# A change to a kernel

A Trainium2 kernel in Tile for eight cores. Each change is traced through the code before it is run; then its result is given, and at the end why.

## The inputs

From the reference program:

~~~python
D_MODEL = 2048
BATCH = 1
SEQ = 512
DEPTH = 1
CONV_WIDTH = D_MODEL // 2
CONV_KERNEL = 31
SSM_WIDTH = D_MODEL // 2
SSM_GROUP = 16
SSM_GROUPS = SSM_WIDTH // SSM_GROUP
SSM_STATE = 64
N_BRANCHES = 2
IN_WIDTH = 2 * CONV_WIDTH + SSM_WIDTH + N_BRANCHES * D_MODEL
PEER_HEADS = 8
PEER_KEYS = 128
PEER_EXPERTS = PEER_KEYS * PEER_KEYS
PEER_QDIM = 256
PEER_HALF = PEER_QDIM // 2
PEER_TOPK = 16
PEER_TOKEN_BLOCK = 128
RMS_EPS = 1e-6
LN_EPS = 1e-5
DT_MIN = 1e-3
DT_MAX = 1e-1
kernel_name = "hybrid_conv_s5_peer_block"
~~~

The reference program's inputs, by name, type and shape, before any split over the cores:

~~~text
x: bfloat16 [1, 512, 2048]
norm_mix: bfloat16 [1, 2048]
w_in: bfloat16 [1, 2048, 7168]
b_gate: bfloat16 [1, 4096]
conv_w_dw: bfloat16 [1, 31, 1024]
conv_b_dw: bfloat16 [1, 1024]
conv_ln_g: bfloat16 [1, 1024]
conv_ln_b: bfloat16 [1, 1024]
conv_w_out: bfloat16 [1, 1024, 2048]
ssm_a_re: bfloat16 [1, 64, 64]
ssm_a_im: bfloat16 [1, 64, 64]
ssm_log_dt: bfloat16 [1, 64]
ssm_b_re: bfloat16 [1, 64, 64, 16]
ssm_b_im: bfloat16 [1, 64, 64, 16]
ssm_c_re: bfloat16 [1, 64, 16, 64]
ssm_c_im: bfloat16 [1, 64, 16, 64]
ssm_d: bfloat16 [1, 1024]
ssm_w_val: bfloat16 [1, 1024, 2048]
ssm_w_gate: bfloat16 [1, 1024, 2048]
w_out: bfloat16 [1, 2048, 2048]
norm_ffn: bfloat16 [1, 2048]
peer_w_q: bfloat16 [1, 2048, 2048]
peer_sub_keys: bfloat16 [1, 8, 2, 128, 128]
peer_u: bfloat16 [1, 16384, 2048]
peer_v: bfloat16 [1, 16384, 2048]
norm_final: bfloat16 [2048]
~~~

## The kernel

This version passes the check below. Parts that the changes do not touch are left out, as marked.

~~~python
import math
import concourse.bass as bass
import concourse.tile as tile
from concourse import mybir
F32 = mybir.dt.float32
BF = mybir.dt.bfloat16
I32 = mybir.dt.int32
ALU = mybir.AluOpType
ACTF = mybir.ActivationFunctionType
AX = mybir.AxisListType
ALL = ("core_a", "core_b", "hbm")
GROUPS = [list(range(8))]
def input_shard_spec():
    c2 = (None, None, ALL)
    c1 = (None, ALL)
    return {
        "conv_w_dw": c2,
        "conv_b_dw": c1,
        "conv_ln_g": c1,
        "conv_ln_b": c1,
        "conv_w_out": c2,
        "ssm_a_re": (None, ALL, None),
# ... lines 23 to 36 left out
def kernel(tc, ins, outs):
# ... lines 38 to 42 left out
    with st:
        big = st.enter_context(tc.tile_pool(name="big", bufs=1))
        cst = st.enter_context(tc.tile_pool(name="cst", bufs=1))
        wk = st.enter_context(tc.tile_pool(name="wk", bufs=1))
        ps = st.enter_context(tc.tile_pool(name="ps", bufs=1, space=bass.MemoryType.PSUM))
        def B(name, shape, dt, off):
            return big.tile(shape, dt, name=name, offset=off)
        def acc(dt=F32, shape=None):
            return ps.tile(shape or [128, 512], dt, name="acc", tag="acc", bufs=4)
        def sd(dt=F32, shape=None):
            return ps.tile(shape or [128, 512], dt, name="sd", tag="sd", bufs=2)
        def tpb(shape, dt=BF):
            return ps.tile(shape, dt, name="tpb", tag="tpb", bufs=2)
        def work(dt=F32, shape=None):
            return wk.tile(shape or [128, 512], dt, name="work", tag="work", bufs=6)
        def ag(o, i, pattern="R p f -> S p R f", rearr=False):
            with tc.collective(replica_groups=GROUPS, shared_outs=[o], sems=1) as cc:
                (recv,) = cc.sems
                kw = {"rearrange": pattern} if rearr else {"repeat": pattern}
                inc = cc.remote_dma_broadcast_einops(o, i, remote_sem=recv, **kw)
                cc.wait_inc(recv, inc, acquire=[o])
        ET = mybir.EngineType
        st.enter_context(tc.manual_schedule(engines={ET.PE, ET.DVE, ET.Activation}))
        V, S, T, G = nc.vector, nc.scalar, nc.tensor, nc.gpsimd
        dz = B("dz", [128, 512], BF, 18432)
        V.memset(dz[:], 0.0)
        identb = cst.tile([128, 128], BF, name="identb")
        identf = cst.tile([128, 128], F32, name="identf")
        onesf = cst.tile([128, 128], F32, name="onesf")
        G.memset(identf[:], 1.0)
        G.affine_select(out=identf[:], in_=identf[:], pattern=[[-1, 128]], compare_op=ALU.is_equal,
                        fill=0.0, base=0, channel_multiplier=1)
# ... lines 75 to 82 left out
        w_in_v = ins["w_in"][0].rearrange("(k p) n -> p k n", p=128)
        def load_x(dc):
            nc.sync.dma_start(out=x_sb[:, :, dc * 512:(dc + 1) * 512], in_=xv[:, :, dc * 512:(dc + 1) * 512])
        def load_w(o, n, b0, hh):
            nc.sync.dma_start(out=w_in[:, hh * 8:hh * 8 + 8, o:o + n],
                              in_=w_in_v[:, hh * 8:hh * 8 + 8, bass.ds(pid * n + b0, n)])
        a_raw = cst.tile([8, 2, 64], BF, name="a_raw")
        ldt = cst.tile([8, 1], BF, name="ldt")
# ... lines 91 to 93 left out
        braw = cst.tile([128, 2, 4, 16], BF, name="braw")
        for i, nm in enumerate(("ssm_b_re", "ssm_b_im")):
            nc.gpsimd.dma_start(out=braw[:, i], in_=ins[nm][0].rearrange("(P g) n h -> (g n) P h", g=2))
        vr1 = cst.tile([16, 128], BF, name="vr1")
# ... lines 98 to 106 left out
        vr = cst.tile([33, 128], BF, name="vr")
# ... lines 108 to 112 left out
        vr2 = cst.tile([6, 128], BF, name="vr2")
        gff = cst.tile([1, 256], BF, name="gff")
# ... lines 115 to 118 left out
        craw = cst.tile([128, 2, 64], BF, name="craw")
# ... lines 120 to 132 left out
        kraw = cst.tile([128, 2, 128], BF, name="kraw")
# ... lines 134 to 138 left out
        iok = cst.tile([128, 64], F32, name="iok")
        G.iota(iok[:], pattern=[[1, 64]], base=0, channel_multiplier=0, allow_small_or_imprecise_dtypes=True)
        glu = cst.tile([128, 544], BF, name="glu")
        G.memset(glu[:, 0:30], 0.0)
        npow = 9
        XB = B("XB", [128, 2, 8, 4, 32], BF, 0)
        XC = B("XC", [128, 2, npow, 4, 32], BF, 4096)
# ... lines 146 to 149 left out
        I4 = cst.tile([128, 32], BF, name="I4")
        for j in range(4):
            G.tensor_copy(I4[32 * j:32 * j + 32, :], identb[32 * j:32 * j + 32, 32 * j:32 * j + 32])
        wv = cst.tile([128, 8, 4], F32, name="wv")
# ... lines 154 to 157 left out
        def run(*chains):
            for i in range(max(len(c) for c in chains)):
                for c in chains:
                    if i < len(c):
                        c[i]()
        def rsqrt_steps(dst, src, n):
            hx = wk.tile([128, n], F32, name="hx", tag="hx", bufs=2)
            ti = wk.tile([128, n], I32, name="ti", tag="ti", bufs=2)
            yv = wk.tile([128, n], F32, name="yv", tag="yv", bufs=2)
# ... lines 167 to 178 left out
            ]
        def rsqrt(dst, src, n):
            run(rsqrt_steps(dst, src, n))
        pend = []
        def rep_fin():
            r, p = pend.pop(0)
            V.tensor_copy(r[:], p[:])
        def rep_dg(v4):
            dg = work()
            for tt in range(4):
                V.tensor_scalar(dg[:, tt * 128:(tt + 1) * 128], identf[:], v4[:, tt:tt + 1], None, op0=ALU.mult)
            return dg
        def rep_mm(dg, dst=None):
            p = sd()
            T.matmul(p[:], onesf[:], dg[:], start=True, stop=True)
            r = dst if dst is not None else work()
            pend.append((r, p))
            return r
        def rep_rows(v4, dst=None, fin=True):
            r = rep_mm(rep_dg(v4), dst)
            if fin:
                rep_fin()
            return r
        vec = cst.tile([128, 64], F32, name="vec")
# ... lines 203 to 206 left out
        ss = cst.tile([128, 4, 4], F32, name="ss")
        rs = cst.tile([128, 4], F32, name="rs")
        for a in range(4):
            G.tensor_copy(xo[:, :, a * 64:(a + 1) * 64], x_sb[:, :, bass.ds(pid * 64 + a * 512, 64)])
        rrep = cst.tile([128, 512], F32, name="rrep")
        DG = B("DG", [128, 8, 4, 32], BF, 151552)
        pa = acc()
        def x_T(dc):
            for k in range(dc * 4, dc * 4 + 4):
                tp = tpb([128, 512])
                for tt in range(4):
                    T.transpose(tp[:, tt * 128:(tt + 1) * 128], x_sb[:, tt, k * 128:(k + 1) * 128], identb[:])
                V.tensor_scalar(xgT[:, k, :], tp[:], vec[:, k:k + 1], None, op0=ALU.mult)
        def x_sq(dc):
            for tt in range(4):
                junk = wk.tile([128, 512], BF, name="junk", tag="junk", bufs=1)
                S.activation(junk[:], x_sb[:, tt, dc * 512:(dc + 1) * 512], ACTF.Square, accum_out=ss[:, tt, dc:dc + 1])
        def mm_in(p, o, k0, k1):
            for k in range(k0, k1):
                T.matmul(p[:], w_in[:, k, o:o + 128], xgT[:, k, :], start=(k == 0), stop=(k == 15))
        MAGIC = 12582912.0
        TWO_PI = 6.2831850
# ... lines 229 to 232 left out
        dt8 = cst.tile([8, 1], F32, name="dt8")
# ... lines 234 to 244 left out
        ldA = cst.tile([8, 4, 2, 64], F32, name="ldA")
# ... lines 246 to 253 left out
        mk = cst.tile([128, 4, npow], F32, name="mk")
        ang = B("ang", [128, 588], F32, 15872)
        rnd = B("rnd", [128, 588], F32, 73728)
        turn = cst.tile([128, 4], F32, name="turn")
        turn8 = cst.tile([128, 4], F32, name="turn8")
        t8r = cst.tile([128, 4], F32, name="t8r")
# ... lines 260 to 264 left out
        la = cst.tile([128, 4, 4], F32, name="la")
# ... lines 266 to 270 left out
        M_, A_, S_ = ALU.mult, ALU.add, ALU.subtract
        iok9 = iok[:, 0:npow].unsqueeze(1).broadcast_to([128, 4, npow])
        hs = cst.tile([128, 8, 4], F32, name="hs")
# ... lines 274 to 289 left out
        dg0 = rep_dg(rs)
        S.activation(mk[:], mk[:], ACTF.Exp)
        V.tensor_tensor(ang[:, 76:332].rearrange("p (a b) -> p a b", a=4), turn8[:].unsqueeze(2).broadcast_to([128, 4, 64]),
                        iok[:].unsqueeze(1).broadcast_to([128, 4, 64]), op=ALU.mult)
        mm_in(pa, 0, 12, 16)
        pg = acc()
        mm_in(pg, 128, 0, 16)
        V.tensor_scalar(ang[:, 332:588], ang[:, 76:332], 0.25, None, op0=ALU.add)
        V.tensor_scalar(rnd[:], ang[:], MAGIC, MAGIC, op0=ALU.add, op1=ALU.subtract)
        V.tensor_tensor(ang[:], ang[:], rnd[:], op=ALU.subtract)
        S.activation(ang[:], ang[:], ACTF.Sin, scale=TWO_PI)
        sk = ang[:, 0:36].rearrange("p (a b) -> p a b", a=4)
        ck = ang[:, 36:72].rearrange("p (a b) -> p a b", a=4)
# ... lines 303 to 306 left out
        wkr = cst.tile([128, 4, 8], F32, name="wkr")
        wki = cst.tile([128, 4, 8], F32, name="wki")
        t8 = cst.tile([128, 4, 8], F32, name="t8")
        t8b = cst.tile([128, 4, 8], F32, name="t8b")
        frb = hs[:, 2].unsqueeze(2).broadcast_to([128, 4, 8])
        fib = hs[:, 3].unsqueeze(2).broadcast_to([128, 4, 8])
        rep_fin()
        ga = work()
        gg = work()
        V.tensor_tensor(gg[:], pg[:], rrep[:], op=ALU.mult)
        S.activation(gg[:], gg[:], ACTF.Sigmoid)
        V.tensor_tensor(ga[:], pa[:], rrep[:], op=ALU.mult)
        run([
# ... lines 320 to 341 left out
        crd = cst.tile([128, 2, 2, 64], BF, name="crd")
        G.tensor_copy(crd[:], craw[:].unsqueeze(2).broadcast_to([128, 2, 2, 64]))
        pu = acc()
        mm_in(pu, 256, 0, 10)
        pgs = [acc(), acc(), acc(), sd()]
        for j in range(4):
            for P in range(4):
                T.matmul(pgs[P][32 * j:32 * j + 32, :], identb[32 * P:32 * P + 32, 32 * P:32 * P + 32],
                         glu[32 * P:32 * P + 32, 27 + j:539 + j], start=True, stop=True, tile_position=(32 * P, 32 * j))
        pct = sd(BF, [128, 2, 128])
        for i in range(2):
            T.transpose(pct[:, i], crd[:, i].rearrange("p d n -> p (d n)"), identb[:])
        mm_in(pu, 256, 10, 16)
        for P in range(4):
            (S.copy if P % 2 else V.tensor_copy)(G4[:, P, 28:540], pgs[P][:])
        run([
            lambda: tt_(wkr[:], ck[:, :, 0:8], frb, op=M_),
# ... lines 359 to 365 left out
        cm = cst.tile([128, 2, 4, 16], F32, name="cm")
        for g2 in range(2):
            V.tensor_copy(cm[g2 * 64:(g2 + 1) * 64],
                          pct[g2 * 64:(g2 + 1) * 64].rearrange("p i (P g h) -> p i P g h", g=2, h=16)[:, :, :, g2, :])
        tq = [B(f"tq{i}", [128, npow, 4, 16], F32, 65536 + i * 2304 if i < 3 else 76288) for i in range(4)]
        def cplx(d, nk, ar, ai, b, neg_im):
            ar, ai = (v.rearrange("p P k -> p k P").unsqueeze(3).broadcast_to([128, nk, 4, 16]) for v in (ar, ai))
# ... lines 373 to 377 left out
            c0, c1 = slice(0, 16), slice(16, 32)
            G.tensor_tensor(d[h0, 0, :, :, c0], tA[h0], tB[h0], op=ALU.subtract)
            def im(hp, hc):
                if neg_im:
                    V.scalar_tensor_tensor(d[hp, 1, :, :, hc], tC[hp], -1.0, tD[hp], op0=ALU.mult, op1=ALU.subtract)
                else:
                    V.tensor_tensor(d[hp, 1, :, :, hc], tC[hp], tD[hp], op=ALU.add)
            return [
                lambda: V.tensor_tensor(tC, ar, bi, op=ALU.mult),
                lambda: V.tensor_tensor(tD, ai, br, op=ALU.mult),
                lambda: im(h0, c0),
                lambda: im(h1, c1),
                lambda: V.tensor_tensor(d[h1, 0, :, :, c1], tA[h1], tB[h1], op=ALU.subtract),
            ]
        run(cplx(XB, 8, wkr[:], wki[:], braw, False))
        xcs = cplx(XC, 9, ck, sk, cm, True)
        r8 = B("r8", [128, 2, 4, 64], F32, 18432)
        G.memset(r8[:], 1.0)
# ... lines 396 to 398 left out
        KT = B("KT", [128, 8, 128], BF, 13824)
        G.memset(KT[:].rearrange("p a b -> p (a b)").bitcast(F32), 0.0)
        pc = acc()
        for m in range(8):
            for P in range(4):
                T.matmul(pc[32 * P:32 * P + 32, :], DG[:, m, P, :], G4[:, P, 4 * m:4 * m + 512],
                         start=(m == 0), stop=(m == 7), tile_position=(0, 32 * P), skip_group_check=True)
        y = B("y", [128, 512], F32, 149504)
        S.activation(y[:], pc[:], ACTF.Identity, bias=vec[:, 47:48])
        ysq = wk.tile([128, 512], BF, name="ysq", tag="junk", bufs=1)
        S.activation(ysq[:], y[:], ACTF.Square)
        yb = wk.tile([128, 512], BF, name="yb", tag="m", bufs=2)
        V.tensor_copy(yb[:], y[:])
        ujm = cst.tile([128, 8, 64], BF, name="ujm")
# ... lines 413 to 415 left out
        def gate_mm(i, k0=0, k1=16, p=None):
            if p is None:
                p = acc()
            mm_in(p, 384 + i * 128, k0, k1)
            return p
        def gate_fin(i, p):
            gt = work()
            V.tensor_tensor(gt[:], p[:], rrep[:], op=ALU.mult)
            S.activation(sg[:, i], gt[:], ACTF.Sigmoid, bias=vec[:, 51 + i:52 + i])
        g0 = gate_mm(0, 0, 8)
        pst = sd(shape=[128, 2, 4])
        onesb = cst.tile([128, 1], BF, name="onesb")
        G.memset(onesb[:], 1.0)
        for i, src in enumerate((yb, ysq)):
            for tt in range(4):
                T.matmul(pst[:, i, tt:tt + 1], src[:, tt * 128:(tt + 1) * 128], onesb[:], start=True, stop=True)
        stl = cst.tile([128, 8], F32, name="stl")
        V.tensor_copy(stl[:], pst[:].rearrange("p a b -> p (a b)"))
        run(xcs)
        sta = cst.tile([128, 8, 8], F32, name="sta")
        ag(sta[:], stl[:])
        XBT = B("XBT", [128, 2, 8, 128], BF, 9728)
        for comp in range(2):
            for kh in range(2):
                tp = tpb([128, 4, 128])
                for k4 in range(4):
                    T.transpose(tp[:, k4], XB[:, comp, kh * 4 + k4].rearrange("p a b -> p (a b)"), identb[:])
                S.copy(XBT[:, comp, kh * 4:kh * 4 + 4, :], tp[:])
        gate_mm(0, 8, 11, g0)
        tpv3 = tpb([128, 10])
        T.transpose(tpv3[:, 0:6], vr2[:], identb[0:6, 0:6])
        for h in range(2):
            T.transpose(tpv3[:, 6 + 2 * h:7 + 2 * h], gff[:, h:256:2], identb[0:1, 0:1])
        S.copy(vec[:, 49:55], tpv3[:, 0:6])
        S.copy(vec[:, 55:57], tpv3[:, 6:10:2])
        dsk = cst.tile([128, 128], BF, name="dsk")
        G.tensor_scalar(dsk[:], identf[:], vec[:, 50:51], None, op0=ALU.mult)
        pxs = [acc(shape=[128, 2, 64]), acc(shape=[128, 2, 64]), sd(shape=[128, 2, 64]), sd(shape=[128, 2, 64])]
        for comp in range(2):
            for j in range(8):
                for P in range(4):
                    T.matmul(pxs[P][:, comp, :], XBT[32 * P:32 * P + 32, comp, 7 - j, :], ujm[32 * P:32 * P + 32, j, :],
                             start=(j == 0), stop=(j == 7), tile_position=(32 * P, 0), skip_group_check=True)
        xr = B("xr", [128, 2, 512], BF, 147456)
        for j in range(2):
            tp = tpb([128, 512])
            for tt in range(4):
                T.transpose(tp[:, tt * 128:(tt + 1) * 128], xo[:, tt, j:256:2], identb[:])
            S.copy(xr[:, j], tp[:])
        gate_mm(0, 11, 16, g0)
        pk = sd(shape=[128, 8, 32])
        for P in range(4):
            for comp in range(2):
# ... lines 469 to 471 left out
        for P in range(4):
            S.copy(KT[32 * P:32 * P + 32, :, 32 * P:32 * P + 32], pk[32 * P:32 * P + 32])
        ta = work(shape=[128, 2, 4, 64])
        tb = work(shape=[128, 2, 4, 64])
        xt = work(shape=[128, 2, 4, 64])
        wst = work(shape=[128, 2, 4, 64])
        sts = cst.tile([128, 8], F32, name="sts")
        m2 = cst.tile([128, 3, 4], F32, name="m2")
        def rot(dst, src, P):
            tt_(ta[:, :, P] if dst else tb[:, :, P], pxs[P][:], src[:, P].unsqueeze(1).broadcast_to([128, 2, 64]), op=M_)
        rots = [(lambda d=d, c=c, P=P: rot(d, c, P)) for P in range(4) for d, c in ((1, cosb), (0, sinb))]
        run(rots)
        tt_(xt[:, 0], ta[:, 0], tb[:, 1], op=A_)
        tt_(xt[:, 1], ta[:, 1], tb[:, 0], op=S_)
        spv = cst.tile([128, 2, 4, 68], BF, name="spv")
        G.memset(spv[:, :, :, 0:1], 0.0)
        ta2 = work(shape=[128, 2, 4, 64])
        tb2 = work(shape=[128, 2, 4, 64])
        run([
            lambda: V.tensor_tensor_scan(wst[:].rearrange("p a b c -> p (a b c)"), r8[:].rearrange("p a b c -> p (a b c)"),
                                         xt[:].rearrange("p a b c -> p (a b c)"), 0.0, op0=ALU.mult, op1=ALU.add),
            lambda: tt_(ta2[:, 0], wst[:, 0], cosb, op=M_),
            lambda: tt_(tb2[:, 0], wst[:, 0], sinb, op=M_),
# ... lines 495 to 498 left out
        ], [
            lambda: V.tensor_reduce(sts[:], sta[:].rearrange("p r f -> p f r"), axis=AX.X, op=ALU.add),
            lambda: V.scalar_tensor_tensor(m2[:, 1], sts[:, 0:4], 1.0 / 1024 ** 2, sts[:, 0:4], op0=M_, op1=M_),
            lambda: V.scalar_tensor_tensor(m2[:, 2], sts[:, 4:8], 1.0 / 1024, m2[:, 1], op0=M_, op1=S_),
# ... lines 503 to 509 left out
        g1 = gate_mm(1, 0, 8)
        py = sd(shape=[128, 8, 64])
        for k in range(8):
            T.matmul(py[:, k:8, :], KT[:, k, :], ujm[:, 0:8 - k, :], start=(k == 0), stop=False)
        for P in range(4):
            for j in range(8):
                for comp in range(2):
                    T.matmul(py[32 * P:32 * P + 32, j, :], XC[:, comp, j + 1, P, :], spv[:, comp, P, 0:64],
                             start=False, stop=False,
                             tile_position=(0, 32 * P), skip_group_check=True)
        T.matmul(py[:], dsk[:], ujm[:], start=False, stop=True)
        z = cst.tile([128, 512], BF, name="z")
        S.activation(z[:].rearrange("p (c j) -> p j c", j=8), py[:], ACTF.Gelu_apprx_tanh)
        zT = B("zT", [128, 8, 512], BF, 126976 + 8192)
        ag(zT[:], z[:])
        rl = rep_mm(dgl)
        rep_fin()
        ml = rep_mm(dgm)
        V.tensor_tensor(y[:], y[:], rl[:], op=ALU.mult)
        V.tensor_tensor(y[:], y[:], pend.pop(0)[1][:], op=ALU.add)
        ys = cst.tile([128, 512], BF, name="ys")
        S.activation(ys[:], y[:], ACTF.Silu, scale=vec[:, 48:49], bias=vec[:, 49:50])
        ysT = B("ysT", [128, 8, 512], BF, 126976)
        ag(ysT[:], ys[:])
        keysT = cst.tile([128, 2, 128], F32, name="keysT")
        tpk = tpb([128, 2, 128])
        for c in range(2):
            T.transpose(tpk[:, c], kraw[:, c], identb[:])
        S.copy(keysT[:], tpk[:])
        gate_mm(1, 8, 16, g1)
        gate_fin(1, g1)
        ioi = cst.tile([128, 128], I32, name="ioi")
        G.iota(ioi[:], pattern=[[1, 128]], base=0, channel_multiplier=0)
        codes = cst.tile([128, 50], I32, name="codes")
# ... lines 544 to 548 left out
        io16 = cst.tile([128, 16], BF, name="io16")
        G.tensor_copy(io16[:], ioi[:, 0:16])
        ohio = cst.tile([128, 128, 8], BF, name="ohio")
# ... lines 552 to 554 left out
        G.affine_select(out=selT[:], in_=selT[:], pattern=[[-1, 896]], compare_op=ALU.is_equal,
                        fill=0.0, base=384, channel_multiplier=1)
        sel = cst.tile([128, 4, 32], BF, name="sel")
        for tt in range(4):
            G.tensor_copy(sel[:, tt], selT[:, bass.ds(pid * 32 + (384 - 128 * (tt % 2)), 32)])
        UT = []
        uv = ins["peer_u"][0].rearrange("(l m i) (a x) -> a i l m x", m=4, i=32, a=4)
        raws = []
        for l2 in range(8):
            raw = B(f"uraw{l2}", [128, 2, 4, 512], BF, 65536 + (l2 % 2) * 8192)
            for a in range(4):
                nc.sync.dma_start(out=raw[32 * a:32 * a + 32].rearrange("p l m x -> p (l m) x"),
                                  in_=uv[a, :, 2 * l2:2 * l2 + 2].rearrange("i l m x -> i (l m) x"))
            raws.append(raw)
        def u_steps():
            for l in range(16):
                ut = B(f"ut{l}", [128, 8, 128, 2], BF, l * 4096)
                UT.append(ut)
                V.transpose(ut[:].rearrange("p b e s -> p (b e s)").bitcast(F32).rearrange("p (b m i) -> p m b i", b=8, m=4),
                            raws[l // 2][:, l % 2].rearrange("p m x -> p (m x)").bitcast(F32).rearrange(
                                "p (m b q) -> p m b q", m=4, b=8))
                yield
        ugen = u_steps()
        def fill(n):
            for _ in range(n):
                next(ugen, None)
        fill(2)
        def br(i, zz, j):
            p = acc()
            for k in range(8):
                T.matmul(p[:], wb3[:, i, k, j * 128:(j + 1) * 128], zz[:, k, :], start=(k == 0), stop=(k == 7))
            return p
        mTs = []
        for j in range(2):
            pgt = br(2, zT, j)
            sgt = work()
            S.activation(sgt[:], pgt[:], ACTF.Sigmoid)
            V.tensor_tensor(sgt[:], sgt[:], sg[:, 2 + j], op=ALU.mult)
            pv = br(1, zT, j)
            V.tensor_tensor(sgt[:], pv[:], sgt[:], op=ALU.mult)
            pb = br(0, ysT, j)
            t0 = work()
            V.tensor_tensor(t0[:], pb[:], sg[:, j], op=ALU.mult)
            m = wk.tile([128, 512], BF, name="m", tag="m", bufs=2)
            V.tensor_tensor(m[:], t0[:], sgt[:], op=ALU.add)
            mT = B(f"mT{j}", [128, 8, 512], BF, 110592 + j * 8192)
            ag(mT[:], m[:])
            mTs.append(mT)
            if j == 0:
                g3 = gate_mm(3)
                gate_fin(3, g3)
            fill(3)
        px1 = [acc(), acc()]
        for j in range(2):
            T.matmul(px1[j][:], identb[:], xr[:, j], start=True, stop=False)
        def out_mm(jj, j):
            for r in range(8):
                T.matmul(px1[j][:], w_out[:, 2 * r + jj, j:256:2], mTs[jj][:, r, :],
                         start=False, stop=(jj == 1 and r == 7))
        out_mm(0, 0)
        out_mm(0, 1)
        x1T = B("x1T", [128, 2, 512], F32, 151552)
        x1gT = [B(f"x1gT{j}", [128, 8, 512], BF, 126976 + j * 8192) for j in range(2)]
        st2a = cst.tile([128, 8, 8], F32, name="st2a")
        st2 = cst.tile([128, 8], F32, name="st2")
        with tc.collective(replica_groups=GROUPS, shared_outs=[x1gT[0][:], x1gT[1][:], st2a[:]], sems=3) as cc:
            incs = []
            sqs = []
            def send(o, i):
                incs.append(cc.remote_dma_broadcast_einops(o, i, remote_sem=cc.sems[len(incs)], repeat="R p f -> S p R f"))
            for j in range(2):
                out_mm(1, j)
                x1g = wk.tile([128, 512], BF, name="x1g", tag="m", bufs=2)
                V.tensor_scalar(x1g[:], px1[j][:], vec[:, 55 + j:56 + j], None, op0=ALU.mult)
                send(x1gT[j][:], x1g[:])
                sq = work(BF)
                S.activation(sq[:], px1[j][:], ACTF.Square)
                sqs.append(sq)
                S.copy(x1T[:, j], px1[j][:])
            pst2 = sd(shape=[128, 2, 4])
            for j in range(2):
                for tt in range(4):
                    T.matmul(pst2[:, j, tt:tt + 1], sqs[j][:, tt * 128:(tt + 1) * 128], onesb[:], start=True, stop=True)
            V.tensor_copy(st2[:], pst2[:].rearrange("p a b -> p (a b)"))
            send(st2a[:], st2[:])
            for j, o in enumerate((x1gT[0][:], x1gT[1][:], st2a[:])):
                cc.wait_inc(cc.sems[j], incs[j], acquire=[o])
        x1tok = cst.tile([128, 4, 256], F32, name="x1tok")
        for tt in range(4):
            tp = sd(shape=[128, 256])
            for j in range(2):
                T.transpose(tp[:, j * 128:(j + 1) * 128], x1T[:, j, tt * 128:(tt + 1) * 128], identf[:])
            S.copy(x1tok[:, tt].rearrange("p (q s) -> p s q", s=2), tp[:].rearrange("p (s q) -> p s q", s=2))
        fill(3)
        pq = [acc(), acc()]
        def q_mm(jj, c):
            for r in range(8):
                T.matmul(pq[c][:], w_q[:, 2 * r + jj, c * 128:(c + 1) * 128], x1gT[jj][:, r, :],
                         start=(jj == 0 and r == 0), stop=(jj == 1 and r == 7))
        q_mm(0, 0)
        q_mm(0, 1)
        rs2 = cst.tile([128, 4], F32, name="rs2")
        V.tensor_reduce(rs2[:], st2a[:].rearrange("p r (a b) -> p b r a", a=2), axis=AX.XY, op=ALU.add)
        V.tensor_scalar(rs2[:], rs2[:], 1.0 / 2048, 1e-6, op0=ALU.mult, op1=ALU.add)
        rsqrt(rs2[:], rs2[:], 4)
        rrep2 = cst.tile([128, 512], F32, name="rrep2")
        qT = B("qT", [128, 2, 512], F32, 122880)
        for c in range(2):
            q_mm(1, c)
            (S.copy if c == 0 else V.tensor_copy)(qT[:, c], pq[c][:])
        dg2 = rep_dg(rs2)
        sS = B("sS", [128, 4, 2, 128], F32, 143360)
        W = B("W", [128, 16, 512], BF, 81920)
        def u_mm(l):
            p = acc()
            for jj in range(2):
                for r in range(8):
                    T.matmul(p[:], UT[l][:, r, :, jj], x1gT[jj][:, r, :],
                             start=(jj == 0 and r == 0), stop=(jj == 1 and r == 7))
            return p
        def u_fin(l, p):
            t = work()
            V.tensor_tensor(t[:], p[:], rrep2[:], op=ALU.mult)
            S.activation(W[:, l], t[:], ACTF.Gelu_apprx_tanh)
        pus = [u_mm(0)]
        rep_mm(dg2, rrep2)
        rep_fin()
        pss = [sd(shape=[128, 2, 2, 128]) for _ in range(2)]
        for c in range(2):
            for tt in range(4):
                T.matmul(pss[tt // 2][:, tt % 2, c], qT[:, c, tt * 128:(tt + 1) * 128], keysT[:, c, :], start=True, stop=True)
        for tt in range(4):
            V.tensor_scalar(sS[:, tt], pss[tt // 2][:, tt % 2], rs2[:, tt:tt + 1], None, op0=ALU.mult)
        for l in range(1, 4):
            pus.append(u_mm(l))
        done = [0]
        def u_pop():
            u_fin(done[0], pus[done[0]])
            done[0] += 1
        def u_push():
            pus.append(u_mm(len(pus)))
        def u_next():
            u_pop()
            u_push()
        u_next()
        fill(1)
        sI = sS[:].bitcast(I32).rearrange("p a c n -> p (a c) n")
        V.scalar_tensor_tensor(sI, sI, -128, ioi[:].unsqueeze(1).broadcast_to([128, 8, 128]),
                               op0=ALU.bitwise_and, op1=ALU.bitwise_or)
        top = cst.tile([128, 4, 2, 16], F32, name="top")
        for tt in range(4):
            for c in range(2):
                V.max(top[:, tt, c, 0:8], sS[:, tt, c])
                s2 = wk.tile([128, 128], F32, name="s2", tag="s2", bufs=2)
                V.match_replace(s2[:], top[:, tt, c, 0:8], sS[:, tt, c], -3.0e38)
# ... lines 710 to 713 left out
        idi = cst.tile([128, 4, 2, 16], I32, name="idi")
        V.tensor_scalar(idi[:], top[:].bitcast(I32), 127, None, op0=ALU.bitwise_and)
        idf = cst.tile([128, 4, 2, 16], BF, name="idf")
        V.tensor_copy(idf[:], idi[:])
        cand = cst.tile([128, 4, 50], F32, name="cand")
        o = 0
        for a, na, nb in segs:
            V.tensor_tensor(cand[:, :, o:o + na * nb].rearrange("p t (a b) -> p t a b", a=na),
                            top[:, :, 0, a:a + na].unsqueeze(3).broadcast_to([128, 4, na, nb]),
                            top[:, :, 1, 0:nb].unsqueeze(2).broadcast_to([128, 4, na, nb]), op=ALU.add)
            o += na * nb
        cI = cand[:].bitcast(I32)
        V.scalar_tensor_tensor(cI, cI, -256, codes[:].unsqueeze(1).broadcast_to([128, 4, 50]),
                               op0=ALU.bitwise_and, op1=ALU.bitwise_or)
        best = cst.tile([128, 4, 16], F32, name="best")
        for tt in range(4):
            V.max(best[:, tt, 0:8], cand[:, tt])
            c2 = wk.tile([128, 50], F32, name="c2", tag="c2", bufs=2)
# ... lines 732 to 735 left out
        ab = cst.tile([128, 2, 4, 16], I32, name="ab")
# ... lines 737 to 739 left out
        abf = cst.tile([128, 2, 4, 16], BF, name="abf")
        V.tensor_copy(abf[:], ab[:])
        negm = cst.tile([128, 4], F32, name="negm")
        V.tensor_scalar(negm[:], best[:, :, 0], -1.0, None, op0=ALU.mult)
        ex = cst.tile([128, 4, 16], F32, name="ex")
        zz = cst.tile([128, 4], F32, name="zz")
        for tt in range(4):
            S.activation(ex[:, tt], best[:, tt], ACTF.Exp, bias=negm[:, tt:tt + 1], accum_out=zz[:, tt:tt + 1])
        V.reciprocal(zz[:], zz[:])
        pl = cst.tile([128, 4, 3, 16], BF, name="pl")
        V.tensor_tensor(pl[:, :, 2], ex[:], zz[:].unsqueeze(2).broadcast_to([128, 4, 16]), op=ALU.mult)
        for c in range(2):
# ... lines 752 to 756 left out
            red = wk.tile([128, 4, 16], F32, name="red", tag="red", bufs=1)
            V.tensor_reduce(red[:], eqv, axis=AX.X, op=ALU.add)
            V.tensor_copy(pl[:, :, c], red[:])
            if c == 0:
                fill(1)
                u_next()
        rec = B("rec", [128, 8, 192], BF, 147456)
        ag(rec[:], pl[:].rearrange("p a b c -> p (a b c)"))
        fill(32)
        u_next()
        u_pop()
        u_pop()
        vv = ins["peer_v"][0].rearrange("(l p) d -> l p d", p=128)
        VT = [B(f"vt{l}", [128, 2048], BF, l * 4096 if l < 12 else 65536 + (l - 12) * 4096) for l in range(16)]
        psel = sd(shape=[128, 3, 64])
        recT = B("recT", [128, 12, 8, 16], BF, 150528)
        V.tensor_copy(recT[:], rec[:].rearrange("p h (t k) -> p t h k", k=16))
        for l in range(12, 16):
            V.memset(VT[l][:, 0:1], 0.0)
        for l in range(16):
            nc.sync.dma_start(out=VT[l][:], in_=vv[l])
        for q in range(3):
            for tt in range(4):
                hh = tt // 2
                T.matmul(psel[:, q, hh * 32:hh * 32 + 32], recT[:, tt * 3 + q].rearrange("p h k -> p (h k)"), sel[:, tt],
                         start=(tt % 2 == 0), stop=(tt % 2 == 1))
        idxT = cst.tile([128, 3, 64], BF, name="idxT")
        V.tensor_copy(idxT[:], psel[:])
        Gs = [B(f"Gs{hh}", [128, 8, 16, 32], BF, 98304 + hh * 8192) for hh in range(2)]
        Gr = [B(f"Gr{hh}", [128, 8, 16, 32], BF, 143360 + hh * 8192) for hh in range(2)]
        ohs = {}
        def oh_make(jc):
            oa = B(f"oa{jc}", [128, 128, 8], BF, 114688 + (jc % 2) * 2048)
            ob = B(f"ob{jc}", [128, 128, 8], BF, 114688 + 4096 + (jc % 2) * 2048)
            ia, ib, wt = (idxT[:, i, jc * 8:jc * 8 + 8].unsqueeze(1).broadcast_to([128, 128, 8]) for i in range(3))
            V.tensor_tensor(ob[:], ohio[:], ib, op=ALU.is_equal)
            V.tensor_tensor(oa[:], ohio[:], ia, op=ALU.is_equal)
            V.tensor_tensor(oa[:], oa[:], wt, op=ALU.mult)
            ohs[jc] = (oa, ob)
        def oh_mul(jc):
            oa, ob = ohs.pop(jc)
            for h in range(2):
                p = sd(shape=[128, 4, 128])
                for j in range(4):
                    T.matmul(p[:, j], ob[:, :, h * 4 + j], oa[:, :, h * 4 + j], start=True, stop=True)
                j0 = jc % 4 * 8 + h * 4
                S.copy(Gs[jc // 4][:].rearrange("p s l j -> p j (s l)")[:, j0:j0 + 4, :], p[:])
        def g_ag(hh):
            ag(Gr[hh][:].rearrange("p s l j -> p s (l j)"), Gs[hh][:].rearrange("p s l j -> p s (l j)"),
               "R p S f -> S p R f", rearr=True)
        def w_mul(l0, l1, hh):
            wl = W[:, l0:l1, hh * 256:hh * 256 + 256].rearrange("p l (r j) -> p l r j", r=8)
            V.tensor_tensor(wl, wl, Gr[hh][:, :, l0:l1, :].rearrange("p r l j -> p l r j"), op=ALU.mult)
        u_push()
        oh_make(0)
        oh_make(1)
        oh_mul(0)
        oh_mul(1)
        u_push()
        u_pop()
        oh_make(2)
        oh_make(3)
        oh_mul(2)
        oh_mul(3)
        g_ag(0)
        u_push()
        u_pop()
        oh_make(4)
        oh_make(5)
        u_pop()
        oh_mul(4)
        oh_mul(5)
        u_push()
        oh_make(6)
        oh_make(7)
        u_pop()
        oh_mul(6)
        oh_mul(7)
        g_ag(1)
        u_push()
        u_pop()
        u_push()
        w_mul(0, 4, 0)
        w_mul(4, 8, 0)
        u_pop()
        w_mul(8, 12, 0)
        u_pop()
        w_mul(12, 15, 0)
        u_pop()
        w_mul(15, 16, 0)
        for l in range(0, 16, 4):
            w_mul(l, l + 4, 1)
        gfo = cst.tile([128, 256], BF, name="gfo")
        nc.sync.dma_start(out=gfo[:].rearrange("p (a c) -> p a c", a=4), in_=ins["norm_final"].rearrange("(a r c) -> r a c", r=8, c=64)[bass.ds(pid, 1), :, :].broadcast_to([128, 4, 64]))
        ov = out[0].rearrange("(t p) d -> t p d", p=128)
        fs = cst.tile([128, 4], F32, name="fs")
        def post(tt):
            sm = wk.tile([128, 256], F32, name="sm", tag="sm", bufs=1)
            rcv = rcvs[tt]
            if tt < 3:
                V.tensor_reduce(sm[:], rcv[:].rearrange("p r f -> p f r"), axis=AX.X, op=ALU.add)
                V.tensor_tensor(sm[:], sm[:], x1tok[:, tt], op=ALU.add)
            else:
                p = sd(shape=[128, 256])
                for r in range(8):
                    T.matmul(p[:], identb[:], rcv[:, r, :], start=(r == 0), stop=(r == 7))
                V.tensor_tensor(sm[:], p[:], x1tok[:, tt], op=ALU.add)
            x2 = wk.tile([128, 258], BF, name="x2", tag="x2", bufs=2)
            V.tensor_tensor(x2[:, 0:256], sm[:], gfo[:], op=ALU.mult)
            jk = work(shape=[128, 256])
            sq2 = wk.tile([128, 1], F32, name="sq2", tag="sq2", bufs=2)
            S.activation(jk[:], sm[:], ACTF.Square, accum_out=sq2[:])
            V.tensor_copy(x2[:, 256:257], sq2[:])
            V.tensor_tensor(x2[:, 257:258], sq2[:], x2[:, 256:257], op=ALU.subtract)
            fin = B(f"fin{tt}", [128, 8, 258], BF, 126976 + tt * 4128)
            ag(fin[:], x2[:])
            rf = wk.tile([128, 1], F32, name="rf", tag="rf", bufs=2)
            V.tensor_reduce(rf[:], fin[:, :, 256:258], axis=AX.XY, op=ALU.add)
            V.tensor_scalar(rf[:], rf[:], 1.0 / 2048, 1e-6, op0=ALU.mult, op1=ALU.add)
            rsqrt(rf[:], rf[:], 1)
            ot = B(f"ot{tt}", [128, 4, 8, 64], BF, 143488 + tt * 4096)
            V.tensor_scalar(ot[:].rearrange("p a r c -> p r a c"), fin[:, :, 0:256].rearrange("p r (a c) -> p r a c", a=4),
                            rf[:], None, op0=ALU.mult)
            nc.sync.dma_start(out=ov[tt], in_=ot[:].rearrange("p a r c -> p (a r c)"))
        rcvs = []
        for tt in range(4):
            snd = B(f"snd{tt}", [128, 2048], BF, 98304 + tt * 4096)
            for dc in range(4):
                p = acc()
                for l in range(16):
                    T.matmul(p[:], W[:, l, tt * 128:(tt + 1) * 128], VT[l][:, dc * 512:(dc + 1) * 512],
                             start=(l == 0), stop=(l == 15))
                S.copy(snd[:].rearrange("p (s a c) -> p s a c", s=8, a=4)[:, :, dc, :], p[:].rearrange("p (s c) -> p s c", s=8))
                if dc == 2 and tt > 0:
                    post(tt - 1)
            rcv = B(f"rcv{tt}", [128, 8, 256], BF, 49152 + tt * 4096)
            ag(rcv[:], snd[:].rearrange("p (s f) -> p s f", s=8), "R p S f -> S p R f", rearr=True)
            rcvs.append(rcv)
        post(3)
~~~

## The check

Each version is built for the chip and then run in the instruction-level simulator with its race detector on. The run must end, and the outputs must be finite and agree with the reference within bounds. A version can fail by a data race, a semaphore race, a deadlock, NaN or inf, wrong values, a read of memory that it has not written, or a refusal by the build. The simulator fills memory that was never written with NaN and refuses most reads of bytes that still belong to an earlier tile. Tile gives a tile its slot at its first write; tiles of one tag take their slots in the order in which the code first writes them, while other ready work may be reordered; a deadlock over slots is found when the kernel is built.

## Change 1, to the kernel above

~~~diff
--- before.py
+++ after.py
@@ -665,12 +665,12 @@
         dg2 = rep_dg(rs2)
         sS = B("sS", [128, 4, 2, 128], F32, 143360)
         W = B("W", [128, 16, 512], BF, 81920)
-        def u_mm(l):
-            p = acc()
-            for jj in range(2):
-                for r in range(8):
-                    T.matmul(p[:], UT[l][:, r, :, jj], x1gT[jj][:, r, :],
-                             start=(jj == 0 and r == 0), stop=(jj == 1 and r == 7))
+        def u_mm(l, p=None, piece=None):
+            if p is None:
+                p = acc()
+            for i in range(16) if piece is None else range(piece * 4, piece * 4 + 4):
+                jj, r = i // 8, i % 8
+                T.matmul(p[:], UT[l][:, r, :, jj], x1gT[jj][:, r, :], start=(i == 0), stop=(i == 15))
             return p
         def u_fin(l, p):
             t = work()
@@ -793,14 +793,20 @@
             V.tensor_tensor(oa[:], ohio[:], ia, op=ALU.is_equal)
             V.tensor_tensor(oa[:], oa[:], wt, op=ALU.mult)
             ohs[jc] = (oa, ob)
-        def oh_mul(jc):
-            oa, ob = ohs.pop(jc)
-            for h in range(2):
-                p = sd(shape=[128, 4, 128])
-                for j in range(4):
-                    T.matmul(p[:, j], ob[:, :, h * 4 + j], oa[:, :, h * 4 + j], start=True, stop=True)
-                j0 = jc % 4 * 8 + h * 4
-                S.copy(Gs[jc // 4][:].rearrange("p s l j -> p j (s l)")[:, j0:j0 + 4, :], p[:])
+        def oh_mul(jc, h):
+            oa, ob = ohs[jc]
+            p = sd(shape=[128, 4, 128])
+            for j in range(4):
+                T.matmul(p[:, j], ob[:, :, h * 4 + j], oa[:, :, h * 4 + j], start=True, stop=True)
+            j0 = jc % 4 * 8 + h * 4
+            S.copy(Gs[jc // 4][:].rearrange("p s l j -> p j (s l)")[:, j0:j0 + 4, :], p[:])
+        def u_push_oh(jc):
+            p = acc()
+            l = len(pus)
+            for i in range(4):
+                u_mm(l, p, i)
+                oh_mul(jc + i // 2, i % 2)
+            pus.append(p)
         def g_ag(hh):
             ag(Gr[hh][:].rearrange("p s l j -> p s (l j)"), Gs[hh][:].rearrange("p s l j -> p s (l j)"),
                "R p S f -> S p R f", rearr=True)
@@ -810,30 +816,22 @@
         u_push()
         oh_make(0)
         oh_make(1)
-        oh_mul(0)
-        oh_mul(1)
-        u_push()
+        u_push_oh(0)
         u_pop()
         oh_make(2)
         oh_make(3)
-        oh_mul(2)
-        oh_mul(3)
+        u_push_oh(2)
         g_ag(0)
-        u_push()
         u_pop()
         oh_make(4)
         oh_make(5)
         u_pop()
-        oh_mul(4)
-        oh_mul(5)
-        u_push()
+        u_push_oh(4)
         oh_make(6)
         oh_make(7)
         u_pop()
-        oh_mul(6)
-        oh_mul(7)
+        u_push_oh(6)
         g_ag(1)
-        u_push()
         u_pop()
         u_push()
         w_mul(0, 4, 0)
@@ -850,46 +848,101 @@
         nc.sync.dma_start(out=gfo[:].rearrange("p (a c) -> p a c", a=4), in_=ins["norm_final"].rearrange("(a r c) -> r a c", r=8, c=64)[bass.ds(pid, 1), :, :].broadcast_to([128, 4, 64]))
         ov = out[0].rearrange("(t p) d -> t p d", p=128)
         fs = cst.tile([128, 4], F32, name="fs")
+        RD = math.sqrt(2048.0)
+        mhalf = cst.tile([128, 1], F32, name="mhalf")
+        G.memset(mhalf[:], -0.5)
+        def scale(dst, src, rf):
+            V.tensor_scalar(dst.rearrange("p a r c -> p r a c"), src.rearrange("p r (a c) -> p r a c", c=64),
+                            rf[:], RD, op0=ALU.mult, op1=ALU.mult)
+        def sumsq(x2, n, src):
+            jk = work(shape=[128, 256])
+            S.activation(jk[:, 0:n], src, ACTF.Square, accum_out=x2[:, n:n + 2].bitcast(F32))
+        def sums(fin, n):
+            return fin[:, :, n:n + 2].bitcast(F32)
+        def out_tile(tt):
+            return B(f"ot{tt}", [128, 4, 8, 64], BF, 143488 + tt * 4096)
         def post(tt):
             sm = wk.tile([128, 256], F32, name="sm", tag="sm", bufs=1)
-            rcv = rcvs[tt]
-            if tt < 3:
-                V.tensor_reduce(sm[:], rcv[:].rearrange("p r f -> p f r"), axis=AX.X, op=ALU.add)
-                V.tensor_tensor(sm[:], sm[:], x1tok[:, tt], op=ALU.add)
-            else:
-                p = sd(shape=[128, 256])
-                for r in range(8):
-                    T.matmul(p[:], identb[:], rcv[:, r, :], start=(r == 0), stop=(r == 7))
-                V.tensor_tensor(sm[:], p[:], x1tok[:, tt], op=ALU.add)
+            V.tensor_reduce(sm[:], rcvs[tt][:].rearrange("p r f -> p f r"), axis=AX.X, op=ALU.add)
+            V.tensor_tensor(sm[:], sm[:], x1tok[:, tt], op=ALU.add)
             x2 = wk.tile([128, 258], BF, name="x2", tag="x2", bufs=2)
             V.tensor_tensor(x2[:, 0:256], sm[:], gfo[:], op=ALU.mult)
-            jk = work(shape=[128, 256])
-            sq2 = wk.tile([128, 1], F32, name="sq2", tag="sq2", bufs=2)
-            S.activation(jk[:], sm[:], ACTF.Square, accum_out=sq2[:])
-            V.tensor_copy(x2[:, 256:257], sq2[:])
-            V.tensor_tensor(x2[:, 257:258], sq2[:], x2[:, 256:257], op=ALU.subtract)
+            sumsq(x2, 256, sm[:])
             fin = B(f"fin{tt}", [128, 8, 258], BF, 126976 + tt * 4128)
             ag(fin[:], x2[:])
             rf = wk.tile([128, 1], F32, name="rf", tag="rf", bufs=2)
-            V.tensor_reduce(rf[:], fin[:, :, 256:258], axis=AX.XY, op=ALU.add)
-            V.tensor_scalar(rf[:], rf[:], 1.0 / 2048, 1e-6, op0=ALU.mult, op1=ALU.add)
-            rsqrt(rf[:], rf[:], 1)
-            ot = B(f"ot{tt}", [128, 4, 8, 64], BF, 143488 + tt * 4096)
-            V.tensor_scalar(ot[:].rearrange("p a r c -> p r a c"), fin[:, :, 0:256].rearrange("p r (a c) -> p r a c", a=4),
-                            rf[:], None, op0=ALU.mult)
+            V.tensor_reduce(rf[:], sums(fin, 256), axis=AX.XY, op=ALU.add)
+            V.tensor_scalar(rf[:], rf[:], 2048e-6, None, op0=ALU.add)
+            G.tensor_tensor(rf[:], rf[:], mhalf[:], op=ALU.pow)
+            ot = out_tile(tt)
+            scale(ot[:], fin[:, :, 0:256], rf)
             nc.sync.dma_start(out=ov[tt], in_=ot[:].rearrange("p a r c -> p (a r c)"))
+        def v_mm(tt, dc):
+            p = acc()
+            for l in range(16):
+                T.matmul(p[:], W[:, l, tt * 128:(tt + 1) * 128], VT[l][:, dc * 512:(dc + 1) * 512],
+                         start=(l == 0), stop=(l == 15))
+            return p
+        A2A = "R p S f -> S p R f"
         rcvs = []
-        for tt in range(4):
+        for tt in range(3):
             snd = B(f"snd{tt}", [128, 2048], BF, 98304 + tt * 4096)
             for dc in range(4):
-                p = acc()
-                for l in range(16):
-                    T.matmul(p[:], W[:, l, tt * 128:(tt + 1) * 128], VT[l][:, dc * 512:(dc + 1) * 512],
-                             start=(l == 0), stop=(l == 15))
+                p = v_mm(tt, dc)
                 S.copy(snd[:].rearrange("p (s a c) -> p s a c", s=8, a=4)[:, :, dc, :], p[:].rearrange("p (s c) -> p s c", s=8))
                 if dc == 2 and tt > 0:
                     post(tt - 1)
             rcv = B(f"rcv{tt}", [128, 8, 256], BF, 49152 + tt * 4096)
-            ag(rcv[:], snd[:].rearrange("p (s f) -> p s f", s=8), "R p S f -> S p R f", rearr=True)
+            ag(rcv[:], snd[:].rearrange("p (s f) -> p s f", s=8), A2A, rearr=True)
             rcvs.append(rcv)
-        post(3)
+        sndA = B("sndA", [128, 8, 192], BF, 110592)
+        sndB = B("sndB", [128, 8, 64], BF, 113664)
+        rcvA = B("rcvA", [128, 8, 192], BF, 61440)
+        rcvB = B("rcvB", [128, 8, 64], BF, 64512)
+        finA = B("finA", [128, 8, 194], BF, 139360)
+        finB = B("finB", [128, 8, 66], BF, 114688)
+        x1h = cst.tile([128, 2, 64], BF, name="x1h")
+        G.tensor_copy(x1h[:, 0], x1tok[:, 3, 192:256])
+        G.tensor_tensor(x1h[:, 1], x1tok[:, 3, 192:256], x1h[:, 0], op=ALU.subtract)
+        for dc in range(3):
+            p = v_mm(3, dc)
+            S.copy(sndA[:, :, dc * 64:(dc + 1) * 64], p[:].rearrange("p (s c) -> p s c", s=8))
+            if dc == 1:
+                post(2)
+        ag(rcvA[:], sndA[:], A2A, rearr=True)
+        with tc.collective(replica_groups=GROUPS, shared_outs=[rcvB[:], finA[:], finB[:]], sems=3) as cc:
+            p = v_mm(3, 3)
+            pB = sd(shape=[128, 64])
+            for i in range(2):
+                T.matmul(pB[:], identb[:], x1h[:, i], start=(i == 0), stop=False)
+            S.copy(sndB[:], p[:].rearrange("p (s c) -> p s c", s=8))
+            i0 = cc.remote_dma_broadcast_einops(rcvB[:], sndB[:], remote_sem=cc.sems[0], rearrange=A2A)
+            sm = wk.tile([128, 256], F32, name="sm", tag="sm", bufs=1)
+            V.tensor_reduce(sm[:, 0:192], rcvA[:].rearrange("p r f -> p f r"), axis=AX.X, op=ALU.add)
+            V.tensor_tensor(sm[:, 0:192], sm[:, 0:192], x1tok[:, 3, 0:192], op=ALU.add)
+            x2a = wk.tile([128, 194], BF, name="x2a", tag="x2", bufs=2)
+            V.tensor_tensor(x2a[:, 0:192], sm[:, 0:192], gfo[:, 0:192], op=ALU.mult)
+            sumsq(x2a, 192, sm[:, 0:192])
+            i1 = cc.remote_dma_broadcast_einops(finA[:], x2a[:], remote_sem=cc.sems[1], repeat="R p f -> S p R f")
+            cc.wait_inc(cc.sems[0], i0, acquire=[rcvB[:]])
+            for r in range(8):
+                T.matmul(pB[:], identb[:], rcvB[:, r, :], start=False, stop=(r == 7))
+            x2b = wk.tile([128, 66], BF, name="x2b", tag="x2", bufs=2)
+            sumsq(x2b, 64, pB[:])
+            V.tensor_tensor(x2b[:, 0:64], pB[:], gfo[:, 192:256], op=ALU.mult)
+            i2 = cc.remote_dma_broadcast_einops(finB[:], x2b[:], remote_sem=cc.sems[2], repeat="R p f -> S p R f")
+            cc.wait_inc(cc.sems[1], i1, acquire=[finA[:]])
+            ra = cst.tile([128, 2], F32, name="ra")
+            V.tensor_reduce(ra[:, 0:1], sums(finA, 192), axis=AX.XY, op=ALU.add)
+            V.tensor_scalar(ra[:, 0:1], ra[:, 0:1], 2048e-6, None, op0=ALU.add)
+            cc.wait_inc(cc.sems[2], i2, acquire=[finB[:]])
+        V.tensor_reduce(ra[:, 1:2], sums(finB, 64), axis=AX.XY, op=ALU.add)
+        rf = wk.tile([128, 1], F32, name="rf", tag="rf", bufs=2)
+        V.tensor_tensor(rf[:], ra[:, 1:2], ra[:, 0:1], op=ALU.add)
+        G.tensor_tensor(rf[:], rf[:], mhalf[:], op=ALU.pow)
+        ot = out_tile(3)
+        scale(ot[:, 0:2], finA[:, :, 0:128], rf)
+        nc.sync.dma_start(out=ov[3][:, 0:1024], in_=ot[:, 0:2].rearrange("p a r c -> p (a r c)"))
+        scale(ot[:, 2:3], finA[:, :, 128:192], rf)
+        scale(ot[:, 3:4], finB[:, :, 0:64], rf)
+        nc.scalar.dma_start(out=ov[3][:, 1024:2048], in_=ot[:, 2:4].rearrange("p a r c -> p (a r c)"))
~~~

### Trace

1. Hunks in order.
   - `u_mm` takes an optional `p` and a `piece` of four matmuls (tag acc).
   - `oh_mul` is split by `h` and keeps `ohs[jc]` (tag sd, Gs). `u_push_oh` interleaves four pieces with four `oh_mul` calls, and the call sequence is regrouped.
   - New: `mhalf`, `scale`, `sumsq`, `sums`, `out_tile`. `post` loses its `tt == 3` branch, `sq2` and the tail's `rsqrt`. It sends an fp32 sum in two BF columns and uses a Pool `pow`.
   - The V loop runs for three tiles. Tile 3 is split into sndA/rcvA/finA (columns 0:192) and sndB/rcvB/finB (64 columns), with a three-semaphore collective, a PSUM tile `pB`, `x1h`, `ra` and an output DMA on the Activation queue.

2. Does the split matmul still form one group? Pieces 0 to 3 give i = 0..3, 4..7, 8..11 and 12..15. jj is 0 for i below 8 and 1 from 8, and r = i % 8. `start=(i == 0)` is in piece 0 and `stop=(i == 15)` is in piece 3. The `oh_mul` matmuls in between carry `start=True`. The Trainium skill's PSUM page says that such a start clears the written-bits of its own bank only. `oh_mul` writes an sd tile and the group is in an acc tile, each a full 2 KiB bank, so the partial sum survives.

3. Are four acc slots enough? Pushes from `u_push()` before `oh_make(0)` onward number one, four grouped and one final: six, as before. Sixteen pushes in all therefore leave ten pushed before (0..9). The later pops number eight, so eight are popped before (0..7), and 8 and 9 are outstanding. Three of the earlier `u_next` calls would lie in omitted lines; the counts agree with W having 16 rows.
   - Push 10: three outstanding. `u_push_oh(0)` = 11: four.
   - Pop 8, then `u_push_oh(2)` = 12: four.
   - Pops 9 and 10, then `u_push_oh(4)` = 13: three.
   - Pop 11, then `u_push_oh(6)` = 14: three.
   - Pop 12, push 15, then pops 13, 14 and 15.
   There are never more than four, and every needed pop precedes its push in code.

4. sd and the one-hots: each `u_push_oh` takes four sd tiles over two slots. The third waits for the first one's `S.copy`, which needs only earlier matmuls. `oh_make(2)` reuses the bytes of oa0 after all of `oh_mul(0, ·)` is emitted. `g_ag(0)` comes after jc 0..3 and `g_ag(1)` after 4..7, so every Gs column is written before it is sent.

5. `sumsq`: does the fp32 view fit? Byte 512 in x2, 384 in x2a and 128 in x2b are multiples of 4. Row pitches of 516, 388 and 132 bytes are too, and the fin bases (126976 + 4128·tt, 139360, 114688) also divide by 4. `x2[:, n:n + 2].bitcast(F32)` is [128, 1], written by ScalarE, and the broadcast copies the whole row as BF. The low half of an fp32 may look like a bf16 NaN, but only a DMA handles it as BF; every arithmetic reader uses `sums`. Columns 0:n are written by VectorE before the send.

6. Does the normalisation agree? Old: value · (sum/2048 + 1e-6)^-0.5. New: sqrt(2048) · (sum + 2048e-6)^-0.5, the same number. For tile 3, `ra[:, 0:1]` receives the epsilon term once and `ra[:, 1:2]` none, and they are added. `G.tensor_tensor(... op=ALU.pow)` has SBUF operands only, written by VectorE and by the memset of `mhalf`. The Trainium skill does not say whether Pool's elementwise instruction accepts pow; this remains a residual risk.

7. Byte ranges of the new buffers.
   - sndA 110592..113664, sndB ..114688, finB ..115744. snd2 ends at 110592. Earlier tenants include Gs1, mT0 and oa, all with their last readers emitted earlier.
   - rcvA 61440..64512, rcvB ..65536. rcv2 ends at 61440, VT12 begins at 65536, and the earlier tenant UT15 is last read by push 15.
   - finA 139360..142464. fin2 ends at 139360 and ot0 begins at 143488.
   No live pair overlaps. Cst grows by a few hundred bytes at most.

8. Remote arrival: can a peer write into finA or finB too early? Both are in `shared_outs=[rcvB[:], finA[:], finB[:]]`, the form that the x1gT collective uses for buffers sent later inside its block. Each of the three semaphores has one send and one wait. rcvB is read after `cc.wait_inc(cc.sems[0], i0, acquire=[rcvB[:]])`, finA after the sems[1] wait and finB after the sems[2] wait.

9. Can the waits close a cycle? Order: send 0, send 1, wait 0, send 2, wait 1, wait 2. Send 0 needs V matmuls and a ScalarE copy. Send 1 needs rcvA, whose own exchange is complete beforehand. Send 2 needs every core's send 0, and send 0 depends on no later wait. Post(2)'s VectorE `scale` waits for Pool's pow, which needs fin2; fin2 needs only x2 tiles sent before it. The graph is acyclic.

10. `pB`: `x1h` is written by Pool from x1tok, as a high part and a remainder. Two identity matmuls start the sum, with start at i = 0, and eight of rcvB end it with stop at r = 7. Nothing else takes sd between them. ScalarE and VectorE then read one PSUM bank; Tile's bank tracking serialises two engines in one tensor, and `x2b`'s `tensor_tensor` has one PSUM input.

11. Tags: x2 runs slots 0, 1, 0, 1, 0 (x2b), and x2b waits for post(2)'s finished send. sm has one slot and only columns 0:192 are written and read. rf alternates.

12. Output layout: finA columns 0:128 are a = 0, 1; 128:192 is a = 2; finB is a = 3. `ot[:, 0:2]` flattens to 1024 columns, matching `ov[3][:, 0:1024]`, and the rest goes out from the Activation queue, a plain HWDGE copy. gfo[:, 192:256] and x1tok[..., 192:256] are the a = 3 channels.

13. No printed line gives a fault. The riskiest accesses are the reads of finA and rcvB inside an open collective, closed by their own `wait_inc` with `acquire`. The remaining doubts are Pool's pow and the builder's handling of a sliced bitcast. The forecast is a pass, with a build refusal as the next candidate.

Verdict before the run: it passes the check (chance of passing: 77 in 100).

### Result

The version produced NaN or inf.

~~~text
concourse.bass_interp.WorkerFailure: Worker process crashed during simulation: 1 (exit code 1), 5 (exit code 1)
Worker 1 raised bass_rust.NonfiniteError: x2_2096 has 1 nan elements, 0.0030281007751937986%
(The other workers' errors are in this exception's `raised`, and on stderr.)
~~~

## Trying a fix

The message names a tile `x2` with one NaN in 0.003028% of its elements, so 33024 elements, which is 128 × 258: the BF tile that `post` sends. Its columns 0:256 are finite products. Columns 256:258 hold the fp32 sum that `sumsq` writes through `x2[:, n:n + 2].bitcast(F32)`. The low 16 bits of an ordinary sum are arbitrary; exponent bits all ones, about one pattern in 256, read as a bf16 NaN or inf. Step 5 saw this pattern but exempted the DMA, although the run checks the BF elements. `x2a` and `x2b` carry the same slip. A repair can make both BF columns finite numbers that still carry the sum closely: a rounded part and its remainder, as in the kernel before the change. Mending `sumsq` and `sums` covers all five sends and keeps the collective's operands unchanged.

~~~diff
--- before.py
+++ after.py
@@ -856,8 +856,10 @@
                             rf[:], RD, op0=ALU.mult, op1=ALU.mult)
         def sumsq(x2, n, src):
-            jk = work(shape=[128, 256])
-            S.activation(jk[:, 0:n], src, ACTF.Square, accum_out=x2[:, n:n + 2].bitcast(F32))
+            jk = work(shape=[128, 258])
+            S.activation(jk[:, 0:n], src, ACTF.Square, accum_out=jk[:, 256:257])
+            V.tensor_copy(x2[:, n:n + 1], jk[:, 256:257])
+            V.tensor_tensor(x2[:, n + 1:n + 2], jk[:, 256:257], x2[:, n:n + 1], op=ALU.subtract)
         def sums(fin, n):
-            return fin[:, :, n:n + 2].bitcast(F32)
+            return fin[:, :, n:n + 2]
         def out_tile(tt):
             return B(f"ot{tt}", [128, 4, 8, 64], BF, 143488 + tt * 4096)
~~~

Both sent columns become finite bf16 values, and the XY reductions add the two parts over eight cores, with about 16 bits of the sum kept as before the change. The accumulator sits in column 256 of `jk`, beside the squares, inside a `work` slot already sized for 512 fp32 values, so no space is added. Risks are one instruction writing two ranges of one tile, and faults in the Pool pow or the split tail that the NaN hid. A pass is likelier. Chance of passing: 82 in 100.

The patched version passed the check.

The run confirms that `x2` fails no longer, and that Pool's `pow` and the split tail pass; the patched version was not run on a chip. The patch cures the fault: both sent columns now hold finite bf16 numbers. It gives up the exact fp32 sum and adds two VectorE instructions per send. Its `x2a` and `x2b` uses follow the same rule, but no run tested them alone. No other printed place needs mending.

## Why change 1 failed

The check counts NaN or inf as a failure, and the runs bear out that a remote send's operand is judged in its own dtype. Before the change, `V.tensor_copy(x2[:, 256:257], sq2[:])` and the subtract kept both columns finite. The objection is the simulator's: source and destination are both BF, the Trainium skill's DMA page has a plain copy as a memcpy, and the sum is read back as fp32. The patch therefore answers the check's rule on finite values, and not a fault that this send is known to meet on a chip.

The trace in hindsight. Step 5 went wrong. It closed the hazard that it had seen with "only a DMA handles it as BF". That assumed, without a line for it, that the finiteness check skips DMA sources. The stated check exempts no DMA, and the removed pair of a rounded copy and a subtract was a hint of why the kernel had avoided raw bits. Step 5's arithmetic on alignment holds.

Step 9 also errs in mechanism: it places the `cc.wait_inc` calls in an execution order. They execute nothing by default; later accesses to the `acquire` buffers wait. Its finding of no cycle still stands.

Step 13 is false where it says "No printed line gives a fault": `ag(fin[:], x2[:])` is printed and sends the raw bits as BF, and the reads of finA and rcvB that it called riskiest did no harm. Its doubt about Pool's pow is settled, since the patched version keeps it and passes. The sliced bitcast was no obstacle to the build either: the failing version contained it and reached the simulator.

To carry over. When a change packs fp32 bits into a bf16 tile, check every later operand that covers those columns in bf16, DMA and remote sends included: this simulator judges the bits in the operand's dtype, so send the value as finite bf16 parts, a rounded value and its remainder, where that precision is enough.
